# A change to a kernel

A Trainium2 kernel in Tile. Each change is traced through the code before it is run; then its result is given, and at the end why.

## The inputs

From the reference program:

~~~python
D_MODEL = 2048
BATCH = 1
SEQ = 256
DEPTH = 2
N_A = DEPTH // 2
N_B = DEPTH - N_A
MIX_W = D_MODEL
MEM_HEADS = 4
MEM_HEAD_DIM = 128
MEM_W = MEM_HEADS * MEM_HEAD_DIM
CHUNK = 128
G_HEADS = 12
G_DIM = 128
G_W = G_HEADS * G_DIM
MLA_HEADS = 12
NOPE_DIM = 128
ROPE_DIM = 64
V_DIM = 128
Q_RANK = 512
KV_RANK = 512
Q_BLOCK = 128
ROPE_THETA = 10000.0
D_FF = 5632
CONV_W = 3
EPS = 1e-6
kernel_name = "yoco_gmlp_mla_memxattn_convffn"
_drawn_inputs = setup_inputs
def setup_inputs(seed: int = 0) -> dict:
    key = jax.random.key(seed)
    ks = jax.random.split(key, 26)
    def nrm(k, shape, scale):
        return jax.random.normal(k, shape, jnp.float32) * scale
    def gain(k, shape):
        return 1.0 + 0.05 * jax.random.normal(k, shape, jnp.float32)
    D = D_MODEL
    return {
        "x": nrm(ks[0], (BATCH, SEQ, D), 1.0),
        "mem": nrm(ks[1], (BATCH, 256, D), 1.0),
        "positions": (jnp.arange(SEQ, dtype=jnp.int32)[None, :]
                      + jax.random.randint(ks[2], (BATCH, 1), 0, 1024, dtype=jnp.int32)),
        "g_mix": gain(ks[3], (DEPTH, D)),
        "g_ffn": gain(ks[4], (DEPTH, D)),
        "g_final": gain(ks[5], (D,)),
        "w_in_a": nrm(ks[6], (N_A, D, 2 * G_W + MEM_W), D ** -0.5),
        "g_v": gain(ks[7], (N_A, G_W)),
        "w_sp": nrm(ks[8], (N_A, G_HEADS, CHUNK, CHUNK), CHUNK ** -0.5),
        "b_sp": 1.0 + 0.1 * jax.random.normal(ks[9], (N_A, G_HEADS, CHUNK), jnp.float32),
        "g_kv": gain(ks[10], (D,)),
        "w_kv_a": nrm(ks[11], (D, KV_RANK + ROPE_DIM), D ** -0.5),
        "g_kv_lat": gain(ks[12], (KV_RANK,)),
        "w_in_b": nrm(ks[13], (N_B, D, Q_RANK + MEM_W), D ** -0.5),
        "g_q_lat": gain(ks[14], (N_B, Q_RANK)),
        "w_uq": nrm(ks[15], (N_B, Q_RANK, MLA_HEADS * (NOPE_DIM + ROPE_DIM)), Q_RANK ** -0.5),
        "w_uk": nrm(ks[16], (N_B, KV_RANK, MLA_HEADS, NOPE_DIM), KV_RANK ** -0.5),
        "w_uv": nrm(ks[17], (N_B, KV_RANK, MLA_HEADS, V_DIM), KV_RANK ** -0.5),
        "g_mem": gain(ks[18], (DEPTH, D)),
        "w_mem_kv": nrm(ks[19], (DEPTH, D, 2 * MEM_W), D ** -0.5),
        "w_out": nrm(ks[20], (DEPTH, MIX_W, D), MIX_W ** -0.5),
        "w_ffn_up": nrm(ks[21], (DEPTH, D, 2 * D_FF), D ** -0.5),
        "conv_w": nrm(ks[22], (DEPTH, CONV_W, 2 * D_FF), CONV_W ** -0.5),
        "conv_b": nrm(ks[23], (DEPTH, 2 * D_FF), 0.01),
        "w_ffn_down": nrm(ks[24], (DEPTH, D_FF, D), D_FF ** -0.5),
    }
def setup_inputs(seed=0):
    import zlib
    import numpy as np
    out = dict(_drawn_inputs(seed))
    spreads = {}
    factors = {'g_v': 3.061,
     'g_kv': 5.241,
     'g_kv_lat': 5.228,
     'g_q_lat': 8.0,
     'g_mem': 8.0,
     'conv_b': 6.249}
    for name, (base, spread) in spreads.items():
        noise = np.random.default_rng([zlib.crc32(name.encode()), seed]).standard_normal(out[name].shape)
        drawn = base * np.exp(spread * noise) if base else spread * noise
        out[name] = __import__('jax').numpy.asarray(drawn.astype(out[name].dtype))
    for name, factor in factors.items():
        out[name] = (out[name] * factor).astype(out[name].dtype)
    return out
~~~

## The kernel

This version passes the check below. Parts that the changes do not touch are left out, as marked.

~~~python
import math
from contextlib import ExitStack
import concourse.bass as bass
import concourse.tile as tile
from concourse import mybir
from concourse.masks import make_identity
F32 = mybir.dt.float32
F32R = mybir.dt.float32r
I32 = mybir.dt.int32
BF16 = mybir.dt.bfloat16
AF = mybir.ActivationFunctionType
ALU = mybir.AluOpType
AX = mybir.AxisListType
P = 128
D = 2048
S = 256
NB = D // P
GH = 12
GW = GH * 128
MH = 4
MW = 512
FF = 5632
FB = FF // P
QR = 512
KR = 512
ROPE = 64
HALF = ROPE // 2
THETA = 10000.0
EPS = 1e-6
FF_GROUPS = (4, 4, 3)
def exact_pieces(value, bits, count):
    pieces, rest = [], value
# ... lines 33 to 41 left out
def two_pi_pieces(scale, bits, count):
    from fractions import Fraction
    digits = Fraction(
        "6.283185307179586476925286766559005768394338798750211641949889184615632812572417997256069650684234136"
    ) * Fraction(scale)
    out = []
    rest = digits
    for _ in range(count):
        e = 0
        while Fraction(2) ** (e + 1) <= rest:
            e += 1
        while Fraction(2) ** e > rest:
            e -= 1
        q = Fraction(2) ** (e - bits + 1)
        p = (rest // q) * q
        out.append(float(p))
        rest -= p
    return out
class Kernel:
# ... lines 61 to 65 left out
        self.cp = pool("cp")
# ... lines 67 to 72 left out
    def psum(self, dt=F32):
        return self.ps.tile([P, 512], dt, tag="ps", name=self.uid("ps"))
    def tmp(self, pool, shape, tag, bufs=2, dt=F32):
        return pool.tile(shape, dt, tag=tag, name=self.uid(tag), bufs=bufs)
    def chunk(self, src, nk, ncol, gains=None, twice=False, heads=None):
# ... lines 78 to 110 left out
    def rows(self, w, c0, ncol):
        v = w.rearrange("(k p) c -> p k c", p=P)
        return lambda k, nk: v[:, k : k + nk, c0 : c0 + ncol]
# ... lines 114 to 121 left out
    def gemm_fm(self, src, kbs, nblk, rhs, evict, nk=2, gain=None, hooks={}):
        accs = [self.psum() for _ in range(nblk)]
        for c in range(0, len(kbs), nk):
            g = None if gain is None else [gain(kbs[c + i]) for i in range(nk)]
            hi, lo = self.chunk(src(kbs[c], nk), nk, nblk * P, g)
            for b in range(nblk):
                cols = slice(b * P, (b + 1) * P)
                for i in range(nk):
                    kk = c + i
                    self.mm_fm(accs[b], hi[:, i, cols], lo[:, i, cols], rhs(kbs[kk]), kk == 0, kk == len(kbs) - 1)
            for f in hooks.get(c // nk, ()):
                f()
        for b in range(nblk):
            evict(b, accs[b])
# ... lines 136 to 138 left out
        mm(acc, xh, wh, start=first, stop=False)
        mm(acc, xh, wl, start=False, stop=False)
        mm(acc, xl, wh, start=False, stop=last)
    def gemm_tm(self, src, nkb, ncol, lhs, evict, nk=2, gain=None, hooks={}):
        accs = [self.psum() for _ in range(2)]
        for c in range(0, nkb, nk):
            g = None if gain is None else [gain(c + i) for i in range(nk)]
            hi, lo = self.chunk(src(c, nk), nk, ncol, g)
            for tb in range(2):
                for i in range(nk):
                    k = c + i
                    self.mm_tm(accs[tb][:, :ncol], lhs(k), tb, hi[:, i, :], lo[:, i, :], k == 0, k == nkb - 1)
            for f in hooks.get(c // nk, ()):
                f()
        for tb in range(2):
            evict(tb, accs[tb])
    def join(self, acc, out=None):
# ... lines 156 to 158 left out
        self.nc.vector.tensor_tensor(o, acc[:, :S], cr, ALU.add)
        return o
    def split(self, hl, x):
        nc = self.nc
        nc.scalar.activation(hl[:, :S], x, AF.Copy)
        nc.vector.tensor_tensor(hl[:, S:], x, hl[:, :S].bitcast(F32), ALU.subtract)
    def split_gain(self, hl, x, g):
        nc = self.nc
        nc.scalar.activation(hl[:, :S], x, AF.Copy, scale=g)
        nc.vector.scalar_tensor_tensor(hl[:, S:], x, g, hl[:, :S].bitcast(F32), ALU.mult, ALU.subtract)
    def rstd(self, out, sums, n, pool, tag):
        nc = self.nc
        shape = list(sums.shape)
        v = self.tmp(pool, shape, tag + "v", 1)
        r = self.tmp(pool, shape, tag + "r", 1)
        q = self.tmp(pool, shape, tag + "q", 1)
        nc.vector.tensor_scalar(v, sums, 1.0 / n, EPS, ALU.mult, ALU.add)
        nc.scalar.activation(r, v, AF.Sqrt)
        nc.vector.reciprocal(r, r)
        nc.vector.tensor_tensor(q, r, r, ALU.mult)
        nc.vector.tensor_tensor(q, q, v, ALU.mult)
        nc.vector.tensor_scalar(q, q, -0.5, 1.5, ALU.mult, ALU.add)
        nc.vector.tensor_tensor(out, r, q, ALU.mult)
    def rstd_bc(self, out, ssum, n):
        acc = self.psum()
        self.nc.tensor.matmul(acc[:, :S], self.ones, ssum, start=True, stop=True)
        self.rstd(out, acc[:, :S], n, self.cp, "rb")
    def rstd_tok(self, out, ssum, n):
        acc = self.psum()
        for tb in range(2):
            self.nc.tensor.matmul(acc[:, 2 * tb : 2 * tb + 2], ssum[:, tb * P : (tb + 1) * P], self.ones[:, 0:2], start=True, stop=True)
        a = acc[:, 0:4].rearrange("p (a b) -> p a b", b=2)[:, :, 0]
        self.rstd(out, a, n, self.cp, "rt")
    def square_add(self, ssum, x, first, pool):
        nc = self.nc
        if first:
            nc.gpsimd.tensor_tensor(ssum, x, x, ALU.mult)
        else:
            q = self.tmp(pool, [P, S], "sq", 2)
            nc.gpsimd.tensor_tensor(q, x, x, ALU.mult)
            nc.gpsimd.tensor_tensor(ssum, ssum, q, ALU.add)
    def constants(self):
        nc, cp = self.nc, self.cp
        self.ident = cp.tile([P, P], F32, name="ident")
        make_identity(nc, self.ident)
        self.ones = cp.tile([P, P], F32, name="ones")
        nc.vector.memset(self.ones, 1.0)
        self.gT = cp.tile([P, 148], F32, name="gT")
        self.cT = cp.tile([P, 2, 4, FB * 2], F32, name="cT")
        self.g = {}
        self.ng = 0
    def masks(self):
        nc, cp = self.nc, self.cp
        self.keep = cp.tile([P, P], F32, name="keep")
        nc.gpsimd.memset(self.keep, 1.0)
        nc.gpsimd.affine_select(
            out=self.keep, in_=self.keep, compare_op=ALU.is_ge, fill=0.0, base=0, pattern=[[1, P]], channel_multiplier=-1
        )
        i4 = self.ident.rearrange("p (h a d) -> p h a d", h=2, a=2)
        self.swap = cp.tile([P, P], F32, name="swap")
        s4 = self.swap.rearrange("p (h a d) -> p h a d", h=2, a=2)
        for a in range(2):
            nc.gpsimd.tensor_copy(s4[:, :, a, :], i4[:, :, 1 - a, :])
# ... lines 222 to 228 stand in the diff
        )
        nc.vector.tensor_copy(self.maskb, m)
    def gains(self, names):
        nc, t = self.nc, self.t
        raw = self.tmp(self.gp, [P, P], "graw", 2)
        r = 0
        for name in names:
            src = t[name] if len(t[name].shape) == 1 else t[name].rearrange("l d -> (l d)")
            src = src.rearrange("(k p) -> k p", p=P)
            n = src.shape[0]
            nc.sync.dma_start(out=raw[r : r + n, :], in_=src)
            self.g[name] = self.ng + r
            r += n
        acc = self.psum()
        nc.tensor.transpose(acc[:, :r], raw[:r, :], self.ident[:r, :r])
        nc.vector.tensor_copy(self.gT[:, self.ng : self.ng + r], acc[:, :r])
        self.ng += r
    def conv_consts(self, l):
        nc, t = self.nc, self.t
        nf = 2 * FB
        acc = self.psum()
        for j in range(4):
            cr = self.tmp(self.gp, [nf, P], "craw", 4)
            src = t["conv_w"][l, j] if j < 3 else t["conv_b"][l]
            nc.sync.dma_start(out=cr, in_=src.rearrange("(k p) -> k p", p=P))
            nc.tensor.transpose(acc[:, j * nf : (j + 1) * nf], cr, self.ident[:nf, :nf])
        nc.vector.tensor_copy(self.cT[:, l], acc[:, : 4 * nf].rearrange("p (j k) -> p j k", j=4))
# ... lines 256 to 303 stand in the diff
            self.nc.sync.dma_start(out=tok[tb][:, c], in_=src[tb * P : (tb + 1) * P, c])
    def token_transpose(self, tok, h, put):
        for k in range(4 * h, 4 * h + 4, 2):
            acc = self.psum()
            for i in range(2):
                for tb in range(2):
                    self.nc.tensor.transpose(
# ... lines 311 to 327 stand in the diff
        for tb in range(2):
            dg = self.tmp(self.cp, [P, P], "diag", 2)
            nc.vector.tensor_scalar(dg, self.ident, r[:, tb : tb + 1], None, ALU.mult)
            nc.tensor.matmul(acc[:, tb * P : (tb + 1) * P], self.ones, dg, start=True, stop=True)
        nc.scalar.activation(out, acc[:, :S], AF.Copy)
    def start(self):
        nc, t, tc = self.nc, self.t, self.tc
        self.x = self.ap.tile([P, NB, S], F32, name="xT")
        self.xhl = self.ap.tile([P, NB, 512], F32R, tag="xhl", name=self.uid("xhl"))
        mhl = self.ap.tile([P, NB, 512], F32R, tag="big", name=self.uid("memhl"))
        self.kT = [pool.tile([P, MH, S], F32, name=self.uid("kT")) for pool in (self.mk, self.cp)]
        self.mv = [pool.tile([P, 2, MW], F32, name=self.uid("mv")) for pool in (self.mk, self.cp)]
        self.rt = self.cp.tile([P, 2], F32, name="rt0")
        self.rb = self.tmp(self.cp, [P, S], "rbc", 2)
        with tc.tile_pool(name="st", bufs=1) as st:
            self.gp = st
            mtok = [st.tile([P, D], F32, name=f"mtok{tb}") for tb in range(2)]
            xtok = [st.tile([P, D], F32, name=f"xtok{tb}") for tb in range(2)]
            mrt = st.tile([P, 2], F32, name="mrt")
            mrb = st.tile([P, S], F32, name="mrb")
            def put_mem(k, acc):
                a = acc.rearrange("p (k s) -> p k s", k=2)
                hi = mhl[:, k : k + 2, :S]
                nc.scalar.activation(hi, a, AF.Copy)
                nc.vector.tensor_tensor(mhl[:, k : k + 2, S:], a, hi.bitcast(F32), ALU.subtract)
            def put_x(k, acc):
                for i in range(2):
                    self.split_gain(self.xhl[:, k + i, :], acc[:, i * S : (i + 1) * S], self.gain("g_mix", k + i))
                nc.scalar.activation(self.x[:, k : k + 2, :], acc.rearrange("p (k s) -> p k s", k=2), AF.Copy)
            def mem_piece(h):
                return lambda: (self.token_load(t["mem"][0], mtok, h), self.token_transpose(mtok, h, put_mem))
            load = lambda h: lambda: self.token_load(t["x"][0], xtok, h)
            trans = lambda h: lambda: self.token_transpose(xtok, h, put_x)
            self.token_load(t["mem"][0], mtok, 0)
            self.gains(("g_mem",))
            self.token_transpose(mtok, 0, put_mem)
# ... lines 364 to 378 stand in the diff
                kT, v = self.kT[l], self.mv[l]
                def ek(b, acc):
                    nc.gpsimd.tensor_tensor(kT[:, b, :], self.join(acc), mrb, ALU.mult)
                def ev(tb, acc):
                    nc.scalar.activation(v[:, tb, :], acc, AF.Copy, scale=mrt[:, tb : tb + 1])
                m = lambda k: mhl[:, k, :]
                g = lambda k: self.gain("g_mem", l * NB + k)
                self.gemm_fm(self.rows(w, 0, MW), list(range(NB)), MH, m, ek, gain=g, hooks=hooks[2 * l])
                self.gemm_tm(self.rows(w, MW, MW), NB, MW, m, ev, gain=g, hooks=hooks[2 * l + 1])
    def memory_scores(self, l, h, q, pool):
        nc = self.nc
        acc = self.psum()
# ... lines 391 to 394 left out
        scale = 128 ** -0.5
        a3 = acc.rearrange("p (a m) -> p a m", a=2)
        mx = self.tmp(pool, [P, 2], "mx", 4)
        nc.vector.tensor_reduce(mx, a3, AX.X, ALU.max)
        nc.vector.tensor_scalar(mx, mx, -scale, None, ALU.mult)
        p = self.tmp(pool, [P, 2, S], "mp", 2)
        den = self.tmp(pool, [P, 2], "den", 4)
        for sb in range(2):
            nc.scalar.activation(
                p[:, sb, :], a3[:, sb, :], AF.Exp, bias=mx[:, sb : sb + 1], scale=scale, accum_out=den[:, sb : sb + 1]
            )
        nc.vector.reciprocal(den, den)
# ... lines 407 to 422 stand in the diff
        self.split(hl[:, GH + h, :], o[:, :S])
    def add_residual(self, j, acc):
        nc, x = self.nc, self.x
        nc.vector.tensor_tensor(x[:, j, :], acc[:, :S], x[:, j, :], ALU.add)
        nc.vector.tensor_tensor(x[:, j, :], acc[:, S:], x[:, j, :], ALU.add)
    def new_hl(self):
        self.xhl = self.ap.tile([P, NB, 512], F32R, tag="xhl", name=self.uid("xhl"))
        self.ssum = self.tmp(self.cp, [P, S], "ssum", 2)
    def next_operand(self, j, gain):
        x = self.x[:, j, :]
        if gain is None:
            self.split(self.xhl[:, j, :], x)
        else:
            self.split_gain(self.xhl[:, j, :], x, gain)
        self.square_add(self.ssum, x, j == 0, self.cp)
    def w_out(self, l, hl, order):
        self.new_hl()
        def group(g):
            def evict(b, acc):
                self.add_residual(4 * g + b, acc)
                self.next_operand(4 * g + b, self.gain("g_ffn", l * NB + 4 * g + b))
# ... lines 444 to 454 stand in the diff
            for part, ng in enumerate(FF_GROUPS):
                h = self.ap.tile([P, NB, 512], F32R, tag="big", name=self.uid("h"))
                def conv(b, acc):
                    a = self.tmp(fp, [P, S], "a", 2)
                    nc.gpsimd.tensor_tensor(a, self.join(acc), rb, ALU.mult)
                    c = self.tmp(fp, [P, S], "c", 3)
                    w = lambda j: self.cT[:, l, j, b : b + 1]
                    nc.scalar.activation(c, a, AF.Identity, scale=w(2), bias=w(3))
                    nc.vector.scalar_tensor_tensor(c[:, 1:], a[:, : S - 1], w(1), c[:, 1:], ALU.mult, ALU.add)
                    nc.vector.scalar_tensor_tensor(c[:, 2:], a[:, : S - 2], w(0), c[:, 2:], ALU.mult, ALU.add)
                    return c
                for g in range(g0, g0 + ng):
                    gate = self.tmp(fp, [P, 4, S], "gate", 2)
                    def eg(b, acc):
                        c = conv(4 * g + b, acc)
                        nc.scalar.activation(gate[:, b, :], c, AF.Silu)
                    def ev(b, acc):
                        c = conv(FB + 4 * g + b, acc)
                        hv = self.tmp(fp, [P, S], "hv", 2)
                        nc.vector.tensor_tensor(hv, gate[:, b, :], c, ALU.mult)
                        self.split(h[:, 4 * (g - g0) + b, :], hv)
                    ks = list(range(NB))
                    self.gemm_fm(self.rows(up, g * 512, 512), ks, 4, lambda k: xhl[:, k, :], eg, hooks=first if g == 0 else {})
                    self.gemm_fm(self.rows(up, FF + g * 512, 512), ks, 4, lambda k: xhl[:, k, :], ev)
                last = part == len(FF_GROUPS) - 1
                if last:
                    self.new_hl() if after is not None else None
                for j in range(4):
                    def ed(b, acc):
                        self.add_residual(4 * j + b, acc)
# ... lines 485 to 491 stand in the diff
        w, xhl, rt, rb = t["w_in_a"][0], self.xhl, self.rt, self.rb
        x = lambda k: xhl[:, k, :]
        ks = list(range(NB))
        with ExitStack() as ctx:
# ... lines 496 to 508 stand in the diff
            self.rstd(vr, vt, GW, self.cp, "rt")
            for tb in range(2):
                nc.vector.tensor_scalar(vn[:, tb, :], vn[:, tb, :], vr[:, tb : tb + 1], None, ALU.mult)
            qm = la.tile([P, MH, S], F32, name="qm")
            wT = la.tile([P, GH, P], F32, name="wT")
            bb = la.tile([P, GH, P], F32, name="bb")
            def spatial_weights():
                nc.sync.dma_start(out=bb, in_=t["b_sp"][0].rearrange("(o g) t -> o g t", o=1).to_broadcast([P, GH, P]))
                for g in range(0, GH, 4):
                    raw = self.wp.tile([P, 1024], F32, tag="raw", name=self.uid("raw"), bufs=5)
                    rv = raw[:, :512].rearrange("p (g s) -> p g s", g=4)
                    nc.sync.dma_start(out=rv, in_=t["w_sp"][0, g : g + 4].rearrange("g t s -> t g s"))
                    acc = self.psum()
                    for i in range(4):
                        nc.tensor.transpose(acc[:, i * P : (i + 1) * P], rv[:, i, :], self.ident)
                    for i in range(4):
                        nc.vector.tensor_tensor(wT[:, g + i, :], acc[:, i * P : (i + 1) * P], self.keep, ALU.mult)
            def gates(g0):
                for g in range(g0, g0 + 3):
                    acc = self.psum()
# ... lines 529 to 531 left out
                    for n in range(2):
                        nc.vector.scalar_tensor_tensor(
                            vn[:, n, cols], acc[:, n * P : (n + 1) * P], self.gain("g_v", g), bb[:, g, :], ALU.mult, ALU.add
                        )
            def eq(b, acc):
                nc.gpsimd.tensor_tensor(qm[:, b, :], self.join(acc), rb, ALU.mult)
            hooks = {1: [spatial_weights], **{4 + i: [lambda i=i: gates(3 * i)] for i in range(4)}}
            self.gemm_fm(self.rows(w, 2 * GW, MW), ks, MH, x, eq, hooks=hooks)
            hl = self.ap.tile([P, NB, 512], F32R, tag="big", name=self.uid("mainhl"))
# ... lines 541 to 546 stand in the diff
                    s = self.join(acc)
                    nc.gpsimd.tensor_tensor(s, s, rb, ALU.mult)
                    u = self.tmp(la, [P, S], "u", 2)
                    nc.scalar.activation(u, s, AF.Gelu)
                    u3 = u.rearrange("p (n t) -> p n t", n=2)
                    nc.vector.tensor_tensor(u3, u3, vn[:, :, g * P : (g + 1) * P], ALU.mult)
# ... lines 553 to 562 stand in the diff
        nc, t, tc = self.nc, self.t, self.tc
        xhl, ssum = self.xhl, self.ssum
        rb = self.tmp(self.cp, [P, S], "rbc", 2)
        w, wkv = t["w_in_b"][0], t["w_kv_a"]
        gm = lambda k: self.gain("g_mix", NB + k)
        gk = lambda k: self.gain("g_kv", k)
        ks = list(range(NB))
        x = lambda k: xhl[:, k, :]
        mm, tt = nc.tensor.matmul, nc.vector.tensor_tensor
        with tc.tile_pool(name="lb", bufs=1) as lb:
# ... lines 573 to 577 left out
            lt = ctx.enter_context(tc.tile_pool(name="lt", bufs=1))
            def latent(name):
                lat = lt.tile([P, 4, S], F32, name=name)
                sums = lt.tile([P, S], F32, name=name + "s")
                def evict(b, acc):
                    nc.gpsimd.tensor_tensor(lat[:, b, :], self.join(acc), rb, ALU.mult)
                    self.square_add(sums, lat[:, b, :], b == 0, self.cp)
                def finish(dst, n, gain):
                    r = self.tmp(lt, [P, S], "lr", 2)
                    self.rstd_bc(r, sums, n)
                    for b in range(4):
                        tt(lat[:, b, :], lat[:, b, :], r, ALU.mult)
                        self.split_gain(dst[:, b, :], lat[:, b, :], self.gain(gain, b))
                return evict, finish
            def rotate(dst, a):
                acc = self.psum()
                mm(acc[:, :S], self.swap, a, start=True, stop=True)
                m = self.tmp(lb, [P, S], "rm", 2)
                nc.gpsimd.tensor_tensor(m, a, self.cosT, ALU.mult)
                tt(dst, acc[:, :S], self.sinT, ALU.mult)
                nc.gpsimd.tensor_tensor(dst, dst, m, ALU.add)
            ek, fk = latent("ck")
            self.gemm_fm(self.rows(wkv, 0, KR), ks, 4, x, ek, gain=gk, hooks={1: [lambda: self.rstd_bc(rb, ssum, D)]})
            eq, fq = latent("ql")
            self.gemm_fm(self.rows(w, 0, QR), ks, 4, x, eq, gain=gm, hooks={4: [lambda: fk(chl, KR, "g_kv_lat")]})
            kr = lt.tile([P, S], F32, name="kr")
            acc = self.psum()
            for c in range(0, NB, 8):
                h, l = self.chunk(self.rows(wkv, KR, ROPE)(c, 8), 8, ROPE, [gk(c + i) for i in range(8)], twice=True)
                for i in range(8):
                    k = c + i
                    self.mm_fm(acc, h[:, i, :], l[:, i, :], x(k), k == 0, k == NB - 1)
            nc.gpsimd.tensor_tensor(kr, self.join(acc), rb, ALU.mult)
            def em(b, acc):
                nc.gpsimd.tensor_tensor(qm[:, b, :], self.join(acc), rb, ALU.mult)
            hooks = {2: [lambda: rotate(krT, kr)], 5: [lambda: fq(qhl, QR, "g_q_lat")]}
            self.gemm_fm(self.rows(w, QR, MW), ks, MH, x, em, gain=gm, hooks=hooks)
            hl = self.ap.tile([P, NB, 512], F32R, tag="big", name=self.uid("mainhl"))
            scratch = self.ap.tile([P, NB * 512], F32, tag="xhl", name="scratch")
            v = scratch[:, : 2 * GW].rearrange("p (a c) -> p a c", a=2)
            wuv = t["w_uv"][0].rearrange("r h v -> r (h v)")
            def values(c):
                def ev(tb, acc):
                    nc.scalar.activation(v[:, tb, c * 512 : (c + 1) * 512], acc, AF.Copy)
                self.gemm_tm(self.rows(wuv, c * 512, 512), 4, 512, lambda k: chl[:, k, :], ev)
            values(0)
            ctx.close()
            lp = ctx.enter_context(tc.tile_pool(name="lp", bufs=1))
            wuq = t["w_uq"][0]
            wuk = t["w_uk"][0].rearrange("r h n -> r (h n)")
            HD = 128 + ROPE
            scale = HD ** -0.5
            qn, qr, kn, pa, pm = {}, {}, {}, {}, {}
            def queries(pr):
                accs = [self.psum() for _ in range(3)]
                src = self.rows(wuq, pr * 2 * HD, 2 * HD)
                for c in range(0, 4, 2):
                    hi, lo = self.chunk(src(c, 2), 2, 2 * HD, heads=128)
                    for i in range(2):
                        k = c + i
                        for j, a in enumerate(accs):
                            cols = slice(j * P, (j + 1) * P)
                            self.mm_fm(a, hi[:, i, cols], lo[:, i, cols], qhl[:, k, :], k == 0, k == 3)
                qn[pr] = self.tmp(lp, [P, 3, S], "qn", 2)
                for j in (2, 0, 1):
                    self.join(accs[j], qn[pr][:, j, :])
            def keys(pr):
                kn[pr] = self.tmp(lp, [P, 2, S], "kn", 2)
                def ev(b, acc):
                    self.join(acc, kn[pr][:, b, :])
                self.gemm_fm(self.rows(wuk, pr * 256, 256), list(range(4)), 2, lambda k: chl[:, k, :], ev, nk=4)
            def rotary(pr):
                qr[pr] = self.tmp(lp, [P, S], "qr", 2)
                rotate(qr[pr], qn[pr][:, 2, :])
            def scores(h):
                pr, j = divmod(h, 2)
                rows = slice(j * ROPE, (j + 1) * ROPE)
                sc = self.psum()
                for qb in range(2):
                    n = P * (qb + 1)
                    o = sc[:, qb * P : qb * P + n]
                    q = slice(qb * P, (qb + 1) * P)
                    mm(o, qn[pr][:, j, q], kn[pr][:, j, :n], start=True, stop=False)
                    mm(o[:, qb * P :], self.identb, self.maskb, start=False, stop=False)
                    mm(o, qr[pr][rows, q], krT[rows, :n], start=False, stop=True)
                mx = self.tmp(lp, [P, 2], "mx", 4)
                den = self.tmp(lp, [P, 2], "den", 4)
                p = self.tmp(lp, [P, 3 * P], "p", 4)
                part = (slice(0, P), slice(P, 3 * P))
                for qb in range(2):
                    nc.vector.tensor_reduce(mx[:, qb : qb + 1], sc[:, part[qb]], AX.X, ALU.max)
                nc.vector.tensor_scalar(mx, mx, -scale, None, ALU.mult)
                for qb in range(2):
                    nc.scalar.activation(
                        p[:, part[qb]], sc[:, part[qb]], AF.Exp, bias=mx[:, qb : qb + 1], scale=scale, accum_out=den[:, qb : qb + 1]
                    )
                nc.vector.reciprocal(den, den)
# ... lines 675 to 687 stand in the diff
                mm(o[:, P:S], v[:, 0, cols], pT[:, P:S], start=True, stop=False)
                mm(o[:, P:S], v[:, 1, cols], pT[:, S : S + P], start=False, stop=True)
# ... lines 690 to 701 stand in the diff
                    values(i + 1)
                if i < n:
                    keys(i)
                elif i == n:
                    mscores(0)
                    mscores(1)
# ... lines 708 to 721 stand in the diff
            self.w_out(1, hl, list(range(NB)))
    def run(self):
        nc, tc, t = self.nc, self.tc, self.t
        self.constants()
# ... lines 726 to 747 stand in the diff
                for h in range(2):
                    c = slice(h * 1024, (h + 1) * 1024)
                    if h == 0:
                        nc.vector.tensor_scalar(y[tb][:, c], y[tb][:, c], rt[:, tb : tb + 1], None, ALU.mult)
                    else:
                        nc.scalar.activation(y[tb][:, c], y[tb][:, c], AF.Copy, scale=rt[:, tb : tb + 1])
                    nc.sync.dma_start(out=self.out[0, tb * P : (tb + 1) * P, c], in_=y[tb][:, c])
INV_FREQ = [float(1.0 / (THETA ** (2.0 * i / ROPE))) for i in range(HALF)]
_INS = [
    "x", "mem", "positions", "g_mix", "g_ffn", "g_final", "w_in_a", "g_v", "w_sp", "b_sp", "g_kv", "w_kv_a", "g_kv_lat",
    "w_in_b", "g_q_lat", "w_uq", "w_uk", "w_uv", "g_mem", "w_mem_kv", "w_out", "w_ffn_up", "conv_w", "conv_b", "w_ffn_down",
]
def kernel(**inputs):
# ... lines 761 to 769 left out
    out = nc.dram_tensor("out_y", (1, S, D), F32, kind="ExternalOutput").ap()
# ... lines 771 to 774 left out
~~~

## The check

Each version is built for the chip and then run in the instruction-level simulator with its race detector on. The run must end, and the outputs must be finite and agree with the reference within bounds. A version can fail by a data race, a semaphore race, a deadlock, NaN or inf, wrong values, a read of memory that it has not written, or a refusal by the build. The simulator fills memory that was never written with NaN and refuses most reads of bytes that still belong to an earlier tile. Tile gives a tile its slot at its first write; tiles of one tag take their slots in the order in which the code first writes them, while other ready work may be reordered; a deadlock over slots is found when the kernel is built.

## Change 1, to the kernel above

~~~diff
--- before.py
+++ after.py
@@ -222,7 +222,7 @@
         self.identb = cp.tile([P, P], BF16, name="identb")
         nc.vector.tensor_copy(self.identb, self.ident)
         self.maskb = cp.tile([P, P], BF16, name="maskb")
-        m = cp.tile([P, P], F32, name="mask")
+        m = self.gp.tile([P, P], F32, name="mask")
         nc.gpsimd.memset(m, 0.0)
         nc.gpsimd.affine_select(
             out=m, in_=m, compare_op=ALU.is_ge, fill=-1e30, base=0, pattern=[[-1, P]], channel_multiplier=1
@@ -256,48 +256,50 @@
     def gain(self, name, k):
         c = self.g[name] + k
         return self.gT[:, c : c + 1]
+    def rope_angles(self, rt):
+        nc, t = self.nc, self.t
+        pi = rt.tile([2, P], I32, name="pos_i")
+        nc.sync.dma_start(out=pi, in_=t["positions"].rearrange("b (a p) -> (b a) p", p=P))
+        pf = rt.tile([2, P], F32, name="pos_f")
+        nc.vector.tensor_copy(pf, pi)
+        acc = self.psum()
+        nc.tensor.transpose(acc[:, 0:2], pf, self.ident[:2, :2])
+        pos = rt.tile([P, 2], F32, name="pos")
+        nc.vector.tensor_copy(pos, acc[:, 0:2])
+        inv = rt.tile([P, HALF], F32, name="inv")
+        for i, v in enumerate(INV_FREQ):
+            nc.gpsimd.memset(inv[:, i : i + 1], v)
+        ang = rt.tile([P, 2, HALF], F32, name="ang")
+        for a in range(2):
+            nc.vector.tensor_scalar(ang[:, a, :], inv, pos[:, a : a + 1], None, ALU.mult)
+        k = rt.tile([P, 2, HALF], F32, name="turns")
+        magic = 12582912.0
+        for scale, pieces in ((4096.0, two_pi_pieces(4096, 7, 9)), (1.0, two_pi_pieces(1, 10, 5))):
+            nc.vector.tensor_scalar(k, ang, 1.0 / (2 * math.pi * scale), magic, ALU.mult, ALU.add)
+            nc.vector.tensor_scalar(k, k, magic, None, ALU.subtract)
+            for p in pieces:
+                nc.vector.scalar_tensor_tensor(ang, k, -p, ang, ALU.mult, ALU.add)
+        nc.vector.tensor_scalar(ang, ang, 3.1415925, -3.1415925, ALU.min, ALU.max)
+        cos = rt.tile([P, 2, 4, HALF], F32, name="cos")
+        sin = rt.tile([P, 2, 4, HALF], F32, name="sin")
+        nc.scalar.activation(sin[:, :, 1, :], ang, AF.Sin)
+        nc.scalar.activation(k, ang, AF.Sin, scale=0.5)
+        nc.vector.tensor_tensor(k, k, k, ALU.mult)
+        for j in range(4):
+            nc.vector.tensor_scalar(cos[:, :, j, :], k, -2.0, 1.0, ALU.mult, ALU.add)
+            if j != 1:
+                nc.vector.tensor_scalar(sin[:, :, j, :], sin[:, :, 1, :], 1.0 if j == 3 else -1.0, None, ALU.mult)
+        self.rope = cos, sin
     def rope_tables(self):
-        nc, cp, t = self.nc, self.cp, self.t
+        nc, cp = self.nc, self.cp
         self.cosT = cp.tile([P, S], F32, name="cosT")
         self.sinT = cp.tile([P, S], F32, name="sinT")
-        with self.tc.tile_pool(name="rt", bufs=1) as rt:
-            pi = rt.tile([2, P], I32, name="pos_i")
-            nc.sync.dma_start(out=pi, in_=t["positions"].rearrange("b (a p) -> (b a) p", p=P))
-            pf = rt.tile([2, P], F32, name="pos_f")
-            nc.vector.tensor_copy(pf, pi)
-            acc = self.psum()
-            nc.tensor.transpose(acc[:, 0:2], pf, self.ident[:2, :2])
-            pos = rt.tile([P, 2], F32, name="pos")
-            nc.vector.tensor_copy(pos, acc[:, 0:2])
-            inv = rt.tile([P, HALF], F32, name="inv")
-            for i, v in enumerate(INV_FREQ):
-                nc.gpsimd.memset(inv[:, i : i + 1], v)
-            ang = rt.tile([P, 2, HALF], F32, name="ang")
+        acc = self.psum()
+        for i, x in enumerate(self.rope):
             for a in range(2):
-                nc.vector.tensor_scalar(ang[:, a, :], inv, pos[:, a : a + 1], None, ALU.mult)
-            k = rt.tile([P, 2, HALF], F32, name="turns")
-            magic = 12582912.0
-            for scale, pieces in ((4096.0, two_pi_pieces(4096, 7, 9)), (1.0, two_pi_pieces(1, 10, 5))):
-                nc.vector.tensor_scalar(k, ang, 1.0 / (2 * math.pi * scale), magic, ALU.mult, ALU.add)
-                nc.vector.tensor_scalar(k, k, magic, None, ALU.subtract)
-                for p in pieces:
-                    nc.vector.scalar_tensor_tensor(ang, k, -p, ang, ALU.mult, ALU.add)
-            nc.vector.tensor_scalar(ang, ang, 3.1415925, -3.1415925, ALU.min, ALU.max)
-            cos = rt.tile([P, 2, 4, HALF], F32, name="cos")
-            sin = rt.tile([P, 2, 4, HALF], F32, name="sin")
-            nc.scalar.activation(sin[:, :, 1, :], ang, AF.Sin)
-            nc.scalar.activation(k, ang, AF.Sin, scale=0.5)
-            nc.vector.tensor_tensor(k, k, k, ALU.mult)
-            for j in range(4):
-                nc.vector.tensor_scalar(cos[:, :, j, :], k, -2.0, 1.0, ALU.mult, ALU.add)
-                if j != 1:
-                    nc.vector.tensor_scalar(sin[:, :, j, :], sin[:, :, 1, :], 1.0 if j == 3 else -1.0, None, ALU.mult)
-            acc = self.psum()
-            for i, x in enumerate((cos, sin)):
-                for a in range(2):
-                    nc.tensor.transpose(acc[:, i * S + a * P : i * S + (a + 1) * P], x[:, a].rearrange("p j d -> p (j d)"), self.ident)
-            nc.vector.tensor_copy(self.cosT, acc[:, :S])
-            nc.vector.tensor_copy(self.sinT, acc[:, S:])
+                nc.tensor.transpose(acc[:, i * S + a * P : i * S + (a + 1) * P], x[:, a].rearrange("p j d -> p (j d)"), self.ident)
+        nc.vector.tensor_copy(self.cosT, acc[:, :S])
+        nc.vector.tensor_copy(self.sinT, acc[:, S:])
     def token_load(self, src, tok, h):
         c = slice(h * 512, (h + 1) * 512)
         for tb in range(2):
@@ -311,17 +313,16 @@
                         acc[:, i * S + tb * P : i * S + (tb + 1) * P], tok[tb][:, (k + i) * P : (k + i + 1) * P], self.ident
                     )
             put(k, acc)
-    def token_rstd(self, tok, pool, rt, rb):
+    def token_rstd(self, tok, pool, rt):
         nc = self.nc
         sums = self.tmp(pool, [P, 2], "sums", 1)
         for tb in range(2):
             part = self.tmp(pool, [P, 4], "part", 2)
             for j in range(4):
-                junk = self.psum()
+                junk = self.tmp(pool, [P, 512], "junk", 2)
                 nc.scalar.activation(junk, tok[tb][:, j * 512 : (j + 1) * 512], AF.Square, accum_out=part[:, j : j + 1])
             nc.vector.tensor_reduce(sums[:, tb : tb + 1], part, AX.X, ALU.add)
         self.rstd(rt, sums, D, self.cp, "rt")
-        self.spread(rb, rt)
     def spread(self, out, r):
         nc = self.nc
         acc = self.psum()
@@ -364,15 +365,15 @@
             hooks = [
                 {
                     0: [mem_piece(1)], 2: [mem_piece(2)], 4: [mem_piece(3)], 5: [self.masks],
-                    6: [lambda: self.gains(("g_mix", "g_ffn", "g_final", "g_kv"))],
-                    7: [lambda: self.token_rstd(mtok, st, mrt, mrb)],
+                    6: [lambda: self.token_rstd(mtok, st, mrt)],
+                    7: [lambda: self.gains(("g_mix", "g_ffn", "g_final", "g_kv"))],
                 },
                 {
-                    0: [load(0), load(1)], 1: [load(2), load(3)], 3: [trans(0)], 5: [trans(1)],
+                    0: [load(0), load(1)], 1: [lambda: self.spread(mrb, mrt), load(2), load(3)], 3: [trans(0)], 5: [trans(1)],
                     6: [lambda: self.gains(("g_v", "g_kv_lat", "g_q_lat"))],
                 },
-                {0: [trans(2)], 2: [trans(3)], 4: [lambda: self.token_rstd(xtok, st, self.rt, self.rb)]},
-                {2: [lambda: self.conv_consts(0)], 4: [lambda: self.conv_consts(1)]},
+                {0: [trans(2)], 2: [trans(3)], 4: [lambda: self.token_rstd(xtok, st, self.rt)]},
+                {1: [lambda: self.spread(self.rb, self.rt)], 2: [lambda: self.conv_consts(0)], 4: [lambda: self.conv_consts(1)]},
             ]
             for l in range(2):
                 w = t["w_mem_kv"][l]
@@ -407,16 +408,19 @@
         for sb in range(2):
             nc.gpsimd.tensor_scalar(p[:, sb, :], p[:, sb, :], den[:, sb : sb + 1], None, ALU.mult)
         return p
-    def memory_out(self, l, h, p, hl, pool):
-        nc, v = self.nc, self.mv[l]
+    def memory_turn(self, p, pool, bufs=2):
+        nc = self.nc
         acc = self.psum()
         for mb in range(2):
             for sb in range(2):
                 nc.tensor.transpose(
                     acc[:, mb * S + sb * P : mb * S + (sb + 1) * P], p[:, sb, mb * P : (mb + 1) * P], self.ident
                 )
-        pT = self.tmp(pool, [P, 512], "pT", 2)
+        pT = self.tmp(pool, [P, 512], "pT", bufs)
         nc.scalar.activation(pT, acc, AF.Copy)
+        return pT
+    def memory_out(self, l, h, pT, hl):
+        nc, v = self.nc, self.mv[l]
         o = self.psum()
         for mb in range(2):
             nc.tensor.matmul(o[:, :S], v[:, mb, h * P : (h + 1) * P], pT[:, mb * S : (mb + 1) * S], start=mb == 0, stop=mb == 1)
@@ -444,11 +448,11 @@
             self.gemm_fm(self.rows(self.t["w_out"][l], g * 512, 512), order, 4, lambda k: hl[:, k, :], evict)
         for g in range(4):
             group(g)
-    def ffn(self, l, after, hooks={}):
+    def ffn(self, l, after, later=lambda j: None):
         nc, t = self.nc, self.t
         rb = self.tmp(self.cp, [P, S], "rbc", 2)
         xhl, ssum = self.xhl, self.ssum
-        first = {1: [lambda: self.rstd_bc(rb, ssum, D)], **hooks}
+        first = {1: [lambda: self.rstd_bc(rb, ssum, D)]}
         up, down = t["w_ffn_up"][l], t["w_ffn_down"][l]
         with self.tc.tile_pool(name=self.uid("ff"), bufs=1) as fp:
             g0 = 0
@@ -485,7 +489,11 @@
                         if last:
                             (self.next_operand if after is None else after)(4 * j + b)
                     dn = down[g0 * 512 : (g0 + ng) * 512]
-                    self.gemm_fm(self.rows(dn, j * 512, 512), list(range(4 * ng)), 4, lambda k: h[:, k, :], ed)
+                    hooks = {1 + b: [lambda b=b: later(4 * j - 4 + b)] for b in range(4)} if last and j > 0 else {}
+                    self.gemm_fm(self.rows(dn, j * 512, 512), list(range(4 * ng)), 4, lambda k: h[:, k, :], ed, hooks=hooks)
+                if last:
+                    for b in range(4):
+                        later(12 + b)
                 g0 += ng
     def layer_a(self):
         nc, t, tc = self.nc, self.t, self.tc
@@ -496,13 +504,14 @@
             la = ctx.enter_context(tc.tile_pool(name="la", bufs=1))
             vn = la.tile([P, 2, GW], F32, name="vn")
             vs = la.tile([P, 2, 3], F32, name="vs")
+            zhooks = ({2: [lambda: self.rope_angles(la)]}, {4: [self.rope_tables]}, {})
             for c in range(3):
                 def evz(tb, acc):
                     cols = slice(c * 512, (c + 1) * 512)
                     nc.scalar.activation(vn[:, tb, cols], acc, AF.Gelu, scale=rt[:, tb : tb + 1])
-                    junk = self.psum()
+                    junk = self.tmp(la, [P, 512], "junk", 1)
                     nc.scalar.activation(junk, vn[:, tb, cols], AF.Square, accum_out=vs[:, tb, c : c + 1])
-                self.gemm_tm(self.rows(w, GW + c * 512, 512), NB, 512, x, evz)
+                self.gemm_tm(self.rows(w, GW + c * 512, 512), NB, 512, x, evz, hooks=zhooks[c])
             vt = la.tile([P, 2], F32, name="vt")
             vr = la.tile([P, 2], F32, name="vr")
             nc.vector.tensor_reduce(vt, vs, AX.X, ALU.add)
@@ -541,6 +550,8 @@
             p = {}
             def scores(h):
                 p[h] = self.memory_scores(0, h, qm[:, h, :], la)
+            def turn(h):
+                p[h] = self.memory_turn(p[h], la)
             for c in range(3):
                 def eu(b, acc):
                     g = 4 * c + b
@@ -553,10 +564,14 @@
                     self.split(hl[:, g, :], u)
                 hooks = {}
                 if c < 2:
-                    for i in range(2):
-                        h = 2 * c + i
-                        hooks[3 + i] = [lambda h=h: scores(h)]
-                        hooks[5 + i] = [lambda h=h: self.memory_out(0, h, p[h], hl, la)]
+                    h = 2 * c
+                    hooks = {
+                        2: [lambda h=h: scores(h)],
+                        3: [lambda h=h: scores(h + 1)],
+                        5: [lambda h=h: turn(h), lambda h=h: turn(h + 1)],
+                        6: [lambda h=h: self.memory_out(0, h, p[h], hl)],
+                        7: [lambda h=h: self.memory_out(0, h + 1, p[h + 1], hl)],
+                    }
                 self.gemm_fm(self.rows(w, c * 512, 512), ks, 4, x, eu, hooks=hooks)
             self.w_out(0, hl, [12, 13, 14, 15] + list(range(12)))
     def layer_b(self):
@@ -675,13 +690,16 @@
                 for qb in range(2):
                     nc.gpsimd.tensor_scalar(p[:, part[qb]], p[:, part[qb]], den[:, qb : qb + 1], None, ALU.mult)
                 pa[h] = p
-            def attend(h):
+            def turn(h):
                 p = pa.pop(h)
                 acc = self.psum()
                 for i in range(3):
                     nc.tensor.transpose(acc[:, i * P : (i + 1) * P], p[:, i * P : (i + 1) * P], self.ident)
-                pT = self.tmp(lp, [P, 512], "pT", 2)
+                pT = self.tmp(lp, [P, 512], "pT", 3)
                 nc.scalar.activation(pT[:, : 3 * P], acc[:, : 3 * P], AF.Copy)
+                pa[h] = pT
+            def attend(h):
+                pT = pa.pop(h)
                 o = self.psum()
                 cols = slice(h * P, (h + 1) * P)
                 mm(o[:, :P], v[:, 0, cols], pT[:, :P], start=True, stop=True)
@@ -690,12 +708,17 @@
                 self.split(hl[:, h, :], o[:, :S])
             def mscores(h):
                 pm[h] = self.memory_scores(1, h, qm[:, h, :], lp)
+            def mturn(h):
+                pm[h] = self.memory_turn(pm[h], lp, 3)
             def mout(h):
-                self.memory_out(1, h, pm.pop(h), hl, lp)
+                self.memory_out(1, h, pm.pop(h), hl)
             n = GH // 2
             for i in range(n + 2):
                 if i < n:
                     queries(i)
+                if i >= 2:
+                    turn(2 * i - 4)
+                    turn(2 * i - 3)
                 if 1 <= i <= n:
                     rotary(i - 1)
                 if i < 2:
@@ -708,14 +731,19 @@
                 else:
                     mscores(2)
                     mscores(3)
-                    mout(0)
+                if i >= 2:
+                    attend(2 * i - 4)
+                    attend(2 * i - 3)
                 if 1 <= i <= n:
                     scores(2 * i - 2)
                     scores(2 * i - 1)
-                if i >= 2:
-                    attend(2 * i - 4)
-                    attend(2 * i - 3)
-            mout(1)
+                if i == n:
+                    mturn(0)
+                    mturn(1)
+                    mout(0)
+                    mout(1)
+            mturn(2)
+            mturn(3)
             mout(2)
             mout(3)
             ctx.close()
@@ -726,22 +754,24 @@
         with tc.tile_pool(name="mk", bufs=1) as self.mk:
             self.start()
             self.layer_a()
-        self.ffn(0, lambda j: self.next_operand(j, None), {4: [self.rope_tables]})
+        self.ffn(0, lambda j: self.next_operand(j, None))
         self.layer_b()
         with tc.tile_pool(name="fin", bufs=1) as fin:
             y = [fin.tile([P, D], F32, name=f"y{tb}") for tb in range(2)]
             ssum = fin.tile([P, S], F32, name="fsum")
+            xg = {}
             def final(j):
                 x = self.x[:, j, :]
                 self.square_add(ssum, x, j == 0, self.cp)
-                xg = self.tmp(fin, [P, S], "xg", 2)
-                nc.scalar.activation(xg, x, AF.Copy, scale=self.gain("g_final", j))
+                xg[j] = self.tmp(fin, [P, S], "xg", 5)
+                nc.scalar.activation(xg[j], x, AF.Copy, scale=self.gain("g_final", j))
+            def turn(j):
                 acc = self.psum()
                 for tb in range(2):
-                    nc.tensor.transpose(acc[:, tb * P : (tb + 1) * P], xg[:, tb * P : (tb + 1) * P], self.ident)
+                    nc.tensor.transpose(acc[:, tb * P : (tb + 1) * P], xg[j][:, tb * P : (tb + 1) * P], self.ident)
                 for tb in range(2):
                     nc.scalar.activation(y[tb][:, j * P : (j + 1) * P], acc[:, tb * P : (tb + 1) * P], AF.Copy)
-            self.ffn(1, final)
+            self.ffn(1, final, turn)
             rt = fin.tile([P, 2], F32, name="frt")
             self.rstd_tok(rt, ssum, D)
             for tb in range(2):
~~~

### Trace

1. The hunks, in order.
 - `masks`: tile `m` moves from `cp` to `self.gp`.
 - `rope_angles` is split from `rope_tables`; its tiles come from a passed pool, and `self.rope` carries `cos`, `sin`.
 - `token_rstd` loses the `rb` argument and the `self.spread(rb, rt)` call; `junk` becomes an SBUF tile, tag "junk", 2 slots.
 - `start` hooks: `token_rstd(mtok, ...)` at chunk 6 and `gains` at 7 of dict 0; `spread(mrb, mrt)` at chunk 1 of dict 1; `spread(self.rb, self.rt)` at chunk 1 of dict 3.
 - `memory_out` splits into `memory_turn` and `memory_out`, tag "pT".
 - `ffn`: `hooks` is replaced by `later`, called in the last down projection.
 - `layer_a`: `zhooks`, an SBUF `junk`, and new hook positions for the memory heads.
 - `layer_b`: `turn`/`attend` and `mturn`/`mout`, with "pT" at 3 slots.
 - `run`: `final` splits off `turn`, "xg" at 5 slots.

2. `masks`. Does `self.gp` exist when it runs? `start` sets `self.gp = st` inside the pool, and `masks` is the hook at chunk 5 of the first memory GEMM, inside that `with`. Its last reader, `nc.vector.tensor_copy(self.maskb, m)`, is in the same function. This closes.

3. `rope_angles(la)` is hook 2 of the c=0 GEMM in `layer_a`, and `rope_tables` is hook 4 of c=1. A GEMM with NB=16 and nk=2 has trips 0..7, so both keys fire. `self.rope` is written one GEMM before it is read, and `la` stays open through `layer_a`. `cosT` and `sinT` are read in `layer_b`, after both. The transposes read SBUF and write columns 0..511 of one PSUM tile, a whole bank. The order is sound.

4. `token_rstd`. `junk` is a ScalarE output in SBUF and is never read; `part` receives four accumulations per token block before the reduce. Operands are legal. The function now writes only `rt`, so the writer of `rb` has to be found elsewhere.

5. Who writes `mrb` before its first read? Its reader is `ek`: `nc.gpsimd.tensor_tensor(kT[:, b, :], self.join(acc), mrb, ALU.mult)`. Its only writer is now `lambda: self.spread(mrb, mrt)`, under key 1 of the second dict, `hooks[1]`.
 The calls for l=0 run in this order:
 - `self.gemm_fm(self.rows(w, 0, MW), ..., ek, gain=g, hooks=hooks[0])`
 - `self.gemm_tm(self.rows(w, MW, MW), ..., ev, gain=g, hooks=hooks[1])`

 By hand through `gemm_fm` with 16 blocks, nk=2: trip 0 runs `mem_piece(1)`, trip 2 `mem_piece(2)`, trip 4 `mem_piece(3)`, trip 5 `masks`, trip 6 `token_rstd` (writes `mrt`), trip 7 `gains`. The loop ends, and then `for b in range(nblk): evict(b, accs[b])` calls `ek` for b=0..3. Each call reads all 256 columns of `mrb`. No `spread` has been issued by then.
 Only afterwards does `gemm_tm` start, and its trip 1 calls `spread(mrb, mrt)`.

6. Could something defer `ek` or write `mrb` earlier? `evict` is called directly, not stored; `join` ends by emitting `tensor_tensor` and returning `o`. Lines 156 to 158 inside `join` are left out, but `join` receives only `acc`, not `mrb`. The statement `mrb = st.tile([P, S], F32, name="mrb")` is a bare allocation. The two calls printed before the hook list, `gains(("g_mem",))` and `token_transpose(mtok, 0, put_mem)`, write `gT` and `mhl`. Before the change, `token_rstd(mtok, st, mrt, mrb)` at trip 7 ended in `self.spread(rb, rt)`, ahead of the evictions; that write has gone.
 Could reordering rescue it? Tile derives dependencies from the access history in traced order: a read traced before the write gives a write-after-read edge, which holds `spread` behind the four reads. So the l=0 evictions read a tile with no earlier write: memory that nobody wrote, on every schedule.

7. The same question for `self.rb`: `spread(self.rb, self.rt)` runs in trip 1 of the l=1 `gemm_tm`, after `token_rstd(xtok, ...)` at trip 4 of the preceding `gemm_fm`. Its readers are in `layer_a`, after `start`. That one has its writer in front. `mrt` is read by `ev` at the end of the l=0 `gemm_tm`, after `token_rstd` in the previous GEMM, and is fine. For l=1, `ek` reads `mrb` after the spread, so only layer 0 keys are hit.

8. Moving `gains` to trip 7: "g_mix" is first read in `put_x`, run by `trans(0)` at trip 3 of the next GEMM, after the gains are copied to `gT`. No new early read.

9. `layer_a` memory heads, c=0: `scores(0)` at 2, `scores(1)` at 3, `turn(0)`, `turn(1)` at 5, outputs at 6 and 7. Two "mp" tiles fit 2 slots, and two "pT" tiles fit 2. At c=1 the next "mp" comes after both earlier ones were transposed. No cycle over slots.

10. `layer_b`. At i=2, `turn(0)` and `turn(1)` pop the probabilities made at i=1; `attend(0)`, `attend(1)` pop the turned tiles before `scores(2)`. At i=6 `mscores(0)`, `mscores(1)` precede `mturn(0)`, `mturn(1)`, `mout(0)`, `mout(1)`. At i=7 heads 10 and 11 are turned and attended, `mscores(2)`, `mscores(3)` run, and after the loop their turns and outputs follow. At most two "pT" tiles await use at once, against 3 slots.

11. `ffn(1, final, turn)`. The last part has ng=3, 12 blocks, 6 trips, so hooks 1..4 fire. At j=1 they call `later(0)`..`later(3)`; the evictions then make `xg[4]`..`xg[7]`. At j=3 they call 8..11, and after the loop 12..15. Four "xg" tiles are live against 5 slots. In `ffn(0)`, `later` returns None. Both close.

12. Weighing: the hooks that moved later are in order except one. The first memory key evictions read `mrb` before its only `spread` is issued, and the ordering fixes that on every schedule. The simulator's NaN fill would spread into `kT[0]` and the layer 0 attention, but the unwritten read itself comes first. The expected failure is a read of memory never written.

Verdict before the run: it reads memory that it has not written, or goes out of bounds (chance of passing: 3 in 100).

### Result

The version read memory that it had not written, or went out of bounds.

~~~text
RuntimeError: Attempt to read data for sbuf tensor mrb_96 (id: 24) accessed memory that's uninitialized
~~~

## Trying a fix

Step 5 found this fault: `mrb_96` in the message is the tile `mrb`, which the layer 0 `ek` reads before `spread(mrb, mrt)` under key 1 of `hooks[1]`. The repair must place that write after `token_rstd` at trip 6 and before the evictions; trip 7 of `hooks[0]` does.

~~~diff
--- before.py
+++ after.py
@@ -367,8 +367,8 @@
                     0: [mem_piece(1)], 2: [mem_piece(2)], 4: [mem_piece(3)], 5: [self.masks],
                     6: [lambda: self.token_rstd(mtok, st, mrt)],
-                    7: [lambda: self.gains(("g_mix", "g_ffn", "g_final", "g_kv"))],
+                    7: [lambda: self.gains(("g_mix", "g_ffn", "g_final", "g_kv")), lambda: self.spread(mrb, mrt)],
                 },
                 {
-                    0: [load(0), load(1)], 1: [lambda: self.spread(mrb, mrt), load(2), load(3)], 3: [trans(0)], 5: [trans(1)],
+                    0: [load(0), load(1)], 1: [load(2), load(3)], 3: [trans(0)], 5: [trans(1)],
                     6: [lambda: self.gains(("g_v", "g_kv_lat", "g_q_lat"))],
                 },
~~~

At trip 7 `mrt` has its writer one trip earlier, and `mrb` is complete before the four `ek` calls. The spread stays separate from `token_rstd`, as the change wanted. It takes one PSUM tile beside four accumulators at a trip where the original also spread `mrb`, and no tile is added, so space and slots should hold. The remaining risk is a fault further on, hidden by the early stop; the other moved hooks recount in order. Chance of passing: 94 in 100.

The patched version passed the check.

The run confirms that `mrb` now has a writer before the layer 0 `ek` calls and that the check meets no further fault behind it; the patched version was not run on a chip. The patch cures the fault. It gives up only the later place of this one spread, whose matmuls and copy again come before the first evictions, while the split from `token_rstd` stays. No other printed place needs the same repair.

## Why change 1 failed

The rule is that the bytes of a tile that an instruction such as `tensor_tensor` reads must be written before the read, and a write to the same bytes traced after the read is held behind it. It follows from the order of calls in the code, with the check's refusal of unwritten memory. Before the change, the spread at the end of `token_rstd` kept these lines safe. A chip would be harmed too: the layer 0 keys would be scaled by whatever those SBUF bytes hold (not run).

The trace in hindsight. The forecast was right, by the real cause. Step 5 decided it, by setting the evictions of the first GEMM against a hook of the next.

Step 6 has one slip: "The two calls printed before the hook list"; three are printed, `self.token_load(t["mem"][0], mtok, 0)` being the first. It writes `mtok`, so the finding stands.

Step 6 also met the left-out start of `join` and closed it by what `ek` passes, `acc` alone; the message bears out that nothing there writes `mrb`. The patched version keeps the spread of `self.rb`, the new "pT" and "xg" slot counts and the `rope_angles` split, and it passed, so none of them stops the check.

To carry over. When a write moves to a later place in the code, such as a hook of a later GEMM, list every reader of that tile, including the evictions that run after the earlier GEMM's last hook, and find the write that the code makes before the first of them.
